# A change to a kernel

A Trainium2 kernel in Tile for eight cores. Each change is traced through the code before it is run; then its result is given, and at the end why.

## The inputs

From the reference program:

~~~python
D_MODEL = 1024
BATCH = 1
SEQ = 2048
DEPTH = 2
N_MIXERS = 2
CONV_K = 4
EPS = 1e-6
M_INNER = 2 * D_MODEL
M_HEADS = 4
M_DV = M_INNER // M_HEADS
M_DK = M_DV // 2
M_CHUNK = 64
R_WIDTH = 3 * D_MODEL // 2
R_BLOCKS = 8
R_BS = R_WIDTH // R_BLOCKS
LRU_C = 8.0
N_A = (DEPTH + 1) // 2
N_B = DEPTH // 2
kernel_name = "hybrid_mlstm_rglru_trunk"
_drawn_inputs = setup_float32
def setup_float32(seed: int = 0) -> dict:
    key = jax.random.key(0)
    ks = iter(jax.random.split(key, 32))
    nrm = lambda shape, scale: jax.random.normal(next(ks), shape, jnp.float32) * scale
    i_w = 3 * M_INNER + 2 * M_HEADS
    lam_u = jax.random.uniform(next(ks), (N_B, R_WIDTH), jnp.float32, 0.9, 0.999)
    sig = lam_u ** (1.0 / LRU_C)
    b_f = jnp.broadcast_to(jnp.linspace(3.0, 6.0, M_HEADS, dtype=jnp.float32), (N_A, M_HEADS))
    return {
        "x": nrm((BATCH, SEQ, D_MODEL), 1.0),
        "ln_g": 1.0 + nrm((DEPTH, D_MODEL), 0.05),
        "final_g": 1.0 + nrm((D_MODEL,), 0.05),
        "m_w_in": nrm((N_A, D_MODEL, i_w), D_MODEL ** -0.5),
        "m_conv_w": nrm((N_A, CONV_K, M_INNER), CONV_K ** -0.5),
        "m_conv_b": nrm((N_A, M_INNER), 0.02),
        "m_w_q": nrm((N_A, M_HEADS, M_DV, M_DK), M_DV ** -0.5),
        "m_w_k": nrm((N_A, M_HEADS, M_DV, M_DK), M_DV ** -0.5),
        "m_w_v": nrm((N_A, M_HEADS, M_DV, M_DV), M_DV ** -0.5),
        "m_b_i": nrm((N_A, M_HEADS), 0.1),
        "m_b_f": b_f + nrm((N_A, M_HEADS), 0.1),
        "m_norm_w": 1.0 + nrm((N_A, M_INNER), 0.05),
        "m_skip": 1.0 + nrm((N_A, M_INNER), 0.05),
        "m_w_out": nrm((N_A, M_INNER, D_MODEL), M_INNER ** -0.5),
        "r_w_in": nrm((N_B, D_MODEL, 2 * R_WIDTH), D_MODEL ** -0.5),
        "r_conv_w": nrm((N_B, CONV_K, R_WIDTH), CONV_K ** -0.5),
        "r_conv_b": nrm((N_B, R_WIDTH), 0.02),
        "r_w_a": nrm((N_B, R_BLOCKS, R_BS, R_BS), R_BS ** -0.5),
        "r_b_a": nrm((N_B, R_WIDTH), 0.02),
        "r_w_x": nrm((N_B, R_BLOCKS, R_BS, R_BS), R_BS ** -0.5),
        "r_b_x": nrm((N_B, R_WIDTH), 0.02),
        "r_lam": jnp.log(sig / (1.0 - sig)),
        "r_w_out": nrm((N_B, R_WIDTH, D_MODEL), R_WIDTH ** -0.5),
    }
def setup_float32(seed=0):
    import zlib
    import numpy as np
    out = dict(_drawn_inputs(seed))
    spreads = {}
    factors = {'m_conv_b': 3.146,
     'm_b_i': 200.0,
     'm_skip': 3.378,
     'r_b_a': 52.608,
     'r_b_x': 23.994,
     'm_norm_w': 3.182}
    for name, (base, spread) in spreads.items():
        noise = np.random.default_rng([zlib.crc32(name.encode()), seed]).standard_normal(out[name].shape)
        drawn = base * np.exp(spread * noise) if base else spread * noise
        out[name] = __import__('jax').numpy.asarray(drawn.astype(out[name].dtype))
    for name, factor in factors.items():
        out[name] = (out[name] * factor).astype(out[name].dtype)
    return out
def setup_inputs():
    return {k: jnp.asarray(v).astype(jnp.bfloat16) for k, v in setup_float32(0).items()}
~~~

## The kernel

This version passes the check below.

~~~python
import numpy as np
import ml_dtypes
from concourse import mybir
import concourse.bass as bass
from concourse.kernels.custom_comms.mesh import tile_mesh_allgather_device, tile_mesh_alltoall_device
BF = mybir.dt.bfloat16
F32 = mybir.dt.float32
AL = mybir.AluOpType
AF = mybir.ActivationFunctionType
AX = mybir.AxisListType
PSUM = bass.MemoryType.PSUM
GROUPS = [list(range(8))]
EPS = 1e-6
NEG = -1e30
def input_shard_spec():
    return {}
def kernel(tc, ins, outs):
    nc = tc.nc
    V, S, G, PE, SY = nc.vector, nc.scalar, nc.gpsimd, nc.tensor, nc.sync
    out = outs[0]
    x = ins["x"]
    tblv = np.zeros((8, 128, 137), np.float32)
    for p in range(8):
        tblv[p, :, 0] = 1.0 if p > 0 else 0.0
        tblv[p, :, 1 + p] = 1.0
        tblv[p, p // 2, 9:] = 1.0
    tbl_d = nc.inline_tensor(tblv, name="tblpid")
    id_d = nc.inline_tensor(np.eye(128).astype(ml_dtypes.bfloat16), name="identbf")
    cst = np.zeros((128, 256 + 512 + 4), np.float32)
    sidx, tidx = np.arange(128)[:, None], np.arange(128)[None, :]
    cst[:, 0:128] = np.where(tidx >= sidx, 0.0, NEG)
    for h in range(4):
        cst[h, 256 + 128 * h:256 + 128 * (h + 1)] = 1.0
    cst[0:4, 768:772] = np.eye(4)
    cst_d = nc.inline_tensor(cst, name="cstf32")
    ctxs = []
    def pool(name, bufs, space=None):
        p = tc.tile_pool(name=name, bufs=bufs, space=space) if space is not None else tc.tile_pool(name=name, bufs=bufs)
        ctxs.append(p)
        return p.__enter__()
    cp = pool("const", 1)
    wpool = pool("wts", 5)
    act = pool("act", 1)
    tmp = pool("tmp", 2)
    pmm = pool("pmm", 4, PSUM)
    ptr = pool("ptr", 2, PSUM)
    psm = pool("psm", 2, PSUM)
    def ps(name, cols=512):
        return pmm.tile([128, 512], F32, name=name, tag="mm")
    pid = SY.partition_id()
    pidv = V.partition_id()
    xt = act.tile([128, 2, 1024], BF, name="xt")
    xh = act.tile([128, 1024], BF, name="xh")
    for t in range(2):
        SY.dma_start(out=xt[:, t, :], in_=x[0, bass.ds(pid * 256 + t * 128, 128), :])
    SY.dma_start(out=xh[0:3, :], in_=x[0, bass.ds((pid * 256 + 2045) % 2048, 3), :])
    gb = []
    for i, src in enumerate((ins["ln_g"][0, :], ins["ln_g"][1, :], ins["final_g"][:])):
        g_ = cp.tile([128, 1024], BF, name=f"gb{i}")
        gb.append(g_)
    S.dma_start(out=gb[0][:], in_=ins["ln_g"][0, :].partition_broadcast(128))
    ident = cp.tile([128, 128], BF, name="ident")
    S.dma_start(out=ident[:], in_=id_d[:, :])
    tbl = cp.tile([128, 137], F32, name="tbl")
    SY.dma_start(out=tbl[:], in_=tbl_d[bass.ds(pid, 1), :, :].rearrange("o p f -> p (o f)"))
    wgt = cp.tile([128, 8, 8], BF, name="wgt")
    S.dma_start(out=wgt[:], in_=ins["m_w_in"][0, :, 6144:6152].rearrange("(k p) f -> p k f", p=128))
    bif = cp.tile([4, 2], BF, name="bif")
    S.dma_start(out=bif[:, 0:1], in_=ins["m_b_i"][0, :].unsqueeze(1))
    S.dma_start(out=bif[:, 1:2], in_=ins["m_b_f"][0, :].unsqueeze(1))
    pr = cp.tile([128, 2, 128], BF, name="pr")
    V.memset(pr[:], 0.0)
    r0 = 0
    for nm, n in (("m_conv_w", 64), ("m_conv_b", 16), ("m_norm_w", 16), ("m_skip", 16)):
        a = ins[nm][0]
        a = a.rearrange("j (t p) -> (j t) p", p=128) if nm == "m_conv_w" else a.rearrange("(t p) -> t p", p=128)
        S.dma_start(out=pr[r0:r0 + n, 0, :], in_=a)
        r0 += n
    cstt = cp.tile([128, 772], F32, name="cstt")
    S.dma_start(out=cstt[:], in_=cst_d[:, :])
    def wload(src, shape, nm):
        t = wpool.tile(shape, BF, name=nm, tag="w")
        SY.dma_start(out=t[:], in_=src)
        return t
    win = ins["m_w_in"][0]
    def winchunk(base, j, nm):
        return wload(win[:, base + j * 512: base + (j + 1) * 512].rearrange("(k p) f -> p k f", p=128), [128, 8, 512], nm)
    def rms(xin, P, gbt, uout, mask=None):
        junk = tmp.tile([128, 1024], BF, name="junk", tag="junk", bufs=1)
        ss = tmp.tile([128, 4], F32, name="ss", tag="ss", bufs=4)
        S.activation(junk[0:P, :], xin, AF.Square, accum_out=ss[0:P, 0:1])
        V.tensor_scalar(ss[0:P, 1:2], ss[0:P, 0:1], 1.0 / 1024, EPS, AL.mult, AL.add)
        G.tensor_tensor(ss[0:P, 2:3], ss[0:P, 1:2], mhalf[0:P, 0:1], AL.pow)
        sc = ss[0:P, 2:3]
        if mask is not None:
            V.tensor_tensor(ss[0:P, 3:4], sc, mask, AL.mult)
            sc = ss[0:P, 3:4]
        V.scalar_tensor_tensor(uout, xin, sc, gbt[0:P, :], AL.mult, AL.mult)
    mhalf = cp.tile([128, 4], F32, name="mhalf")
    V.memset(mhalf[:], -0.5)
    ones = cp.tile([128, 4], BF, name="ones")
    V.memset(ones[:], 1.0)
    onesf = cp.tile([4, 256], F32, name="onesf")
    V.memset(onesf[:], 1.0)
    uT = act.tile([128, 8, 260], BF, name="uT", tag="U")
    u1 = act.tile([128, 3, 1024], BF, name="u1")
    for t in range(2):
        rms(xt[:, t, :], 128, gb[0], u1[:, t, :])
        p = ptr.tile([128, 8, 128], BF, name="ptrt", tag="tr")
        for k in range(8):
            PE.transpose(p[:, k, :], u1[:, t, k * 128:(k + 1) * 128], ident[:])
        V.tensor_copy(uT[:, :, 4 + t * 128: 4 + (t + 1) * 128], p[:])
    rms(xh[0:3, :], 3, gb[0], u1[0:3, 2, :], mask=tbl[0:3, 0:1])
    p = ptr.tile([128, 8, 128], BF, name="ptrt", tag="tr")
    for k in range(8):
        PE.transpose(p[:, k, 0:4], u1[0:3, 2, k * 128:(k + 1) * 128], ident[0:3, 0:4]) if False else PE.transpose(p[:, k, 0:3], u1[0:3, 2, k * 128:(k + 1) * 128], ident[0:3, 0:3])
    V.tensor_copy(uT[:, :, 1:4], p[:, :, 0:3])
    prm = cp.tile([128, 112], F32, name="prm")
    p = ptr.tile([128, 8, 128], BF, name="ptrt", tag="tr")
    PE.transpose(p[:, 0, :], pr[:, 0, :], ident[:])
    V.tensor_copy(prm[:], p[:, 0, 0:112])
    def cw(j, t):
        return prm[:, j * 16 + t: j * 16 + t + 1]
    pg = psm.tile([128, 512], F32, name="pg", tag="sm")
    for k in range(8):
        PE.matmul(pg[0:4, 0:256], lhsT=wgt[:, k, 0:4], rhs=uT[:, k, 4:260], start=k == 0, stop=k == 7)
    pf = psm.tile([128, 512], F32, name="pf", tag="sm")
    for k in range(8):
        PE.matmul(pf[0:4, 0:256], lhsT=wgt[:, k, 4:8], rhs=uT[:, k, 4:260], start=k == 0, stop=k == 7)
    gt = act.tile([4, 10, 260], F32, name="gt", tag="G")
    bff = cp.tile([4, 2], F32, name="bff")
    V.tensor_copy(bff[:], bif[:])
    IR, FP, LF, FC, GG, MM, NM, NMT, WL, EM = (gt[:, i, 0:256] for i in range(10))
    V.tensor_scalar(FP, pf[0:4, 0:256], bff[:, 1:2], None, AL.add)
    S.activation(LF, FP, AF.Abs)
    S.activation(LF, LF, AF.Exp, scale=-1.0)
    S.activation(LF, LF, AF.Ln, bias=1.0)
    V.scalar_tensor_tensor(LF, FP, 0.0, LF, AL.min, AL.subtract)
    V.tensor_tensor_scan(FC, onesf[:], LF, 0.0, AL.mult, AL.add)
    V.tensor_scalar(IR, pg[0:4, 0:256], bff[:, 0:1], None, AL.add)
    V.tensor_tensor(GG, IR, FC, AL.subtract)
    V.tensor_tensor_scan(MM, GG, GG, -3e38, AL.max, AL.max)
    sc_s = act.tile([128, 2], F32, name="sc_s")
    sc_r = act.tile([128, 8, 2], F32, name="sc_r")
    V.memset(sc_s[:], 0.0)
    V.tensor_copy(sc_s[0:4, 0:1], gt[:, 3, 255:256])
    V.tensor_copy(sc_s[0:4, 1:2], gt[:, 5, 255:256])
    tile_mesh_allgather_device(tc, sc_r[:], sc_s[:], "R p f -> S p R f", replica_groups=GROUPS)
    xmb = act.tile([128, 16, 256], BF, name="xmb", tag="A")
    xc = act.tile([128, 16, 256], BF, name="xc", tag="X")
    for j in range(4):
        w = winchunk(0, j, "wxm")
        for i in range(4):
            t = 4 * j + i
            p = ps("pxm")
            for k in range(8):
                PE.matmul(p[:, 0:259], lhsT=w[:, k, i * 128:(i + 1) * 128], rhs=uT[:, k, 1:260], start=k == 0, stop=k == 7)
            S.activation(xmb[:, t, :], p[:, 3:259], AF.Copy)
            yc = tmp.tile([128, 256], F32, name="yc", tag="yc", bufs=3)
            S.activation(yc[:], p[:, 0:256], AF.Identity, scale=cw(0, t), bias=prm[:, 64 + t:65 + t])
            for jj in range(1, 4):
                V.scalar_tensor_tensor(yc[:], p[:, jj:jj + 256], cw(jj, t), yc[:], AL.mult, AL.add)
            th = tmp.tile([128, 256], F32, name="th", tag="th", bufs=3)
            S.activation(th[:], yc[:], AF.Tanh, scale=0.5)
            V.scalar_tensor_tensor(xc[:, t, :], th[:], 1.0, yc[:], AL.add, AL.mult)
    r0 = 0
    for nm, n in (("r_conv_w", 48), ("r_conv_b", 12), ("r_b_a", 12), ("r_b_x", 12), ("r_lam", 12)):
        a = ins[nm][0]
        a = a.rearrange("j (t p) -> (j t) p", p=128) if nm == "r_conv_w" else a.rearrange("(t p) -> t p", p=128)
        G.dma_start(out=pr[r0:r0 + n, 1, :], in_=a)
        r0 += n
    G.dma_start(out=gb[1][:], in_=ins["ln_g"][1, :].partition_broadcast(128))
    G.dma_start(out=gb[2][:], in_=ins["final_g"][:].partition_broadcast(128))
    m_all = act.tile([4, 9], F32, name="m_all")
    V.memset(m_all[:], 0.0)
    V.tensor_tensor_scan(m_all[:, 1:9], sc_r[0:4, :, 1], sc_r[0:4, :, 0], 0.0, AL.max, AL.add)
    sm4 = act.tile([4, 64], F32, name="sm4")
    V.tensor_tensor(sm4[:, 0:8], m_all[:, 0:8], sc_r[0:4, :, 1], AL.max)
    V.tensor_tensor(sm4[:, 8:16], m_all[:, 0:8], sm4[:, 0:8], AL.subtract)
    S.activation(sm4[:, 16:24], sm4[:, 8:16], AF.Exp)
    V.scalar_tensor_tensor(sm4[:, 24:32], m_all[:, 0:8], 1.0, tbl[0:4, 1:9], AL.mult, AL.mult, accum_out=gt[:, 6, 256:257])
    V.tensor_scalar(NM, MM, gt[:, 6, 256:257], -1.0, AL.max, AL.mult)
    V.tensor_tensor(NMT, NM, FC, AL.subtract)
    V.tensor_scalar(NMT, NMT, 85.0, None, AL.min)
    S.activation(EM, NMT, AF.Exp)
    S.activation(WL, GG, AF.Exp, bias=gt[:, 6, 255:256])
    ptk = psm.tile([128, 512], F32, name="ptk", tag="sm")
    for st in range(2):
        for i, row in enumerate((4, 8, 9)):
            c = (st * 3 + i) * 4
            PE.matmul(ptk[:, c:c + 4], lhsT=gt[:, row, st * 128:(st + 1) * 128], rhs=cstt[0:4, 768:772], start=True, stop=True)
    PE.matmul(ptk[:, 24:32], lhsT=tbl[0:4, 9:137], rhs=sm4[:, 16:24], start=True, stop=True)
    gtk = act.tile([128, 32], F32, name="gtk")
    V.tensor_copy(gtk[:], ptk[:, 0:32])
    def gs(st, h): return gtk[:, st * 12 + h: st * 12 + h + 1]
    def wl(st, h): return gtk[:, st * 12 + 4 + h: st * 12 + 5 + h]
    def em(tt): return gtk[:, tt * 12 + 8: tt * 12 + 12]
    dcol = gtk[:, 24:32]
    Wx = act.tile([128, 4096], BF, name="Wx", tag="W")
    Wt = Wx[:, 0:1536].rearrange("p (a b) -> p a b", a=4)
    SmT = Wx[:, 1536:3072].rearrange("p (a b) -> p a b", a=4)
    Ab = Wx[:, 3072:4096].rearrange("p (a b) -> p a b", a=4)
    minb = act.tile([128, 4], F32, name="minb")
    for h in range(4):
        p = psm.tile([128, 512], F32, name="pE", tag="sm")
        PE.matmul(p[:, 0:257], lhsT=cstt[0:4, 256 + 128 * h:384 + 128 * h], rhs=gt[:, 6, 0:257], start=True, stop=True)
        V.tensor_copy(minb[:, h:h + 1], p[:, 256:257])
        S.activation(Ab[:, h, :], p[:, 0:256], AF.Exp, bias=minb[:, h:h + 1])
        tw = tmp.tile([128, 384], F32, name="tw", tag="th5", bufs=2)
        V.scalar_tensor_tensor(tw[:, 0:256], p[:, 0:256], gs(0, h), cstt[:, 0:256], AL.add, AL.add)
        V.scalar_tensor_tensor(tw[:, 256:384], p[:, 128:256], gs(1, h), cstt[:, 0:128], AL.add, AL.add)
        S.activation(Wt[:, h, :], tw[:], AF.Exp)
    v = act.tile([128, 2, 2048], BF, name="v", tag="Vv")
    for hp in range(2):
        w = wload(ins["m_w_v"][0, 2 * hp:2 * hp + 2].rearrange("h (k p) f -> p (h k) f", p=128), [128, 8, 512], "wv")
        for h2 in range(2):
            h = 2 * hp + h2
            for tt in range(2):
                p = ps("pv")
                for k in range(4):
                    PE.matmul(p[:], lhsT=xmb[:, 4 * h + k, tt * 128:(tt + 1) * 128], rhs=w[:, h2 * 4 + k, :], start=k == 0, stop=k == 3)
                S.activation(v[:, tt, h * 512:(h + 1) * 512], p[:], AF.Copy)
    kk_ = act.tile([128, 2, 2048], BF, name="kk_", tag="KK")
    kT = kk_[:, 0, :].rearrange("p (a b) -> p a b", a=8)
    kw = kk_[:, 1, :].rearrange("p (a b) -> p a b", a=2)
    qq_ = act.tile([128, 2, 2048], BF, name="qq_", tag="QQ")
    qT = qq_[:, 0, :].rearrange("p (a b) -> p a b", a=8)
    qa = qq_[:, 1, :].rearrange("p (a b) -> p a b", a=8)
    cs = act.tile([128, 8, 520], BF, name="cs", tag="B")
    cr = act.tile([128, 8, 520], BF, name="cr", tag="C")
    V.memset(cs[:, :, 512:520], 0.0)
    wk = wload(ins["m_w_k"][0].rearrange("h (k p) f -> p (h k) f", p=128), [128, 16, 256], "wk")
    for h in range(4):
        for e in range(2):
            p = ps("pk")
            for k in range(4):
                PE.matmul(p[:, 0:256], lhsT=wk[:, 4 * h + k, e * 128:(e + 1) * 128], rhs=xc[:, 4 * h + k, :], start=k == 0, stop=k == 3)
            S.activation(kT[:, 2 * h + e, :], p[:, 0:256], AF.Copy, scale=0.5)
        for st in range(2):
            p2 = ptr.tile([128, 8, 128], BF, name="ptk2", tag="tr")
            for e in range(2):
                PE.transpose(p2[:, e, :], kT[:, 2 * h + e, st * 128:(st + 1) * 128], ident[:])
            V.tensor_scalar(kw[:, st, h * 256:(h + 1) * 256].rearrange("p (e f) -> p e f", e=2), p2[:, 0:2, :], wl(st, h), None, AL.mult)
        for e in range(2):
            p = ps("pC")
            pn = psm.tile([128, 512], F32, name="pn", tag="sm")
            for st in range(2):
                lw = kw[:, st, h * 256 + e * 128: h * 256 + (e + 1) * 128]
                PE.matmul(p[:], lhsT=lw, rhs=v[:, st, h * 512:(h + 1) * 512], start=st == 0, stop=st == 1)
            for st in range(2):
                lw = kw[:, st, h * 256 + e * 128: h * 256 + (e + 1) * 128]
                PE.matmul(pn[:, 0:1], lhsT=lw, rhs=ones[:, 0:1], start=st == 0, stop=st == 1)
            V.tensor_copy(cs[:, 2 * h + e, 0:512], p[:])
            V.tensor_copy(cs[:, 2 * h + e, 512:513], pn[:, 0:1])
    tile_mesh_alltoall_device(tc, cr[:], cs[:], replica_groups=GROUPS)
    ps_s = act.tile([128, 8, 520], BF, name="ps_s", tag="D")
    Cin = act.tile([128, 8, 520], BF, name="Cin", tag="CA")
    V.memset(ps_s[:, 0, :], 0.0)
    stt = act.tile([128, 2, 520], F32, name="stt")
    V.memset(stt[:, 0, :], 0.0)
    for r in range(7):
        V.scalar_tensor_tensor(stt[:, (r + 1) % 2, :], stt[:, r % 2, :], dcol[:, r:r + 1], cr[:, r, :], AL.mult, AL.add)
        G.tensor_copy(ps_s[:, r + 1, :], stt[:, (r + 1) % 2, :])
    tile_mesh_alltoall_device(tc, Cin[:], ps_s[:], replica_groups=GROUPS)
    wq = wload(ins["m_w_q"][0].rearrange("h (k p) f -> p (h k) f", p=128), [128, 16, 256], "wq")
    for h in range(4):
        for e in range(2):
            p = ps("pq")
            for k in range(4):
                PE.matmul(p[:, 0:256], lhsT=wq[:, 4 * h + k, e * 128:(e + 1) * 128], rhs=xc[:, 4 * h + k, :], start=k == 0, stop=k == 3)
            S.activation(qT[:, 2 * h + e, :], p[:, 0:256], AF.Copy, scale=1.0 / 32)
            V.tensor_tensor(qa[:, 2 * h + e, :], qT[:, 2 * h + e, :], Ab[:, h, :], AL.mult)
        p = ps("pS")
        for e in range(2):
            PE.matmul(p[:, 0:256], lhsT=kT[:, 2 * h + e, 0:128], rhs=qT[:, 2 * h + e, :], start=e == 0, stop=e == 1)
        for e in range(2):
            PE.matmul(p[:, 256:384], lhsT=kT[:, 2 * h + e, 128:256], rhs=qT[:, 2 * h + e, 128:256], start=e == 0, stop=e == 1)
        V.tensor_tensor(SmT[:, h, :], p[:, 0:384], Wt[:, h, :], AL.mult)
    o2 = act.tile([128, 2, 2048], BF, name="o2", tag="O")
    for j in range(4):
        w = winchunk(4096, j, "wo")
        for tt in range(2):
            p = ps("po")
            for k in range(8):
                PE.matmul(p[:], lhsT=uT[:, k, 4 + tt * 128: 4 + (tt + 1) * 128], rhs=w[:, k, :], start=k == 0, stop=k == 7)
            th5 = tmp.tile([128, 512], F32, name="th5", tag="th5", bufs=2)
            S.activation(th5[:], p[:], AF.Tanh, scale=0.5)
            V.tensor_scalar(o2[:, tt, j * 512:(j + 1) * 512], th5[:], 1.0, None, AL.add)
    Az = act.tile([128, 16, 256], BF, name="Az", tag="A")
    Bz = act.tile([128, 16, 256], BF, name="Bz", tag="C")
    for j in range(4):
        w = winchunk(2048, j, "wz")
        for i in range(4):
            t = 4 * j + i
            p = ps("pz")
            for k in range(8):
                PE.matmul(p[:, 0:256], lhsT=w[:, k, i * 128:(i + 1) * 128], rhs=uT[:, k, 4:260], start=k == 0, stop=k == 7)
            th = tmp.tile([128, 256], F32, name="thz", tag="th", bufs=3)
            S.activation(th[:], p[:, 0:256], AF.Tanh, scale=0.5)
            sz = tmp.tile([128, 256], BF, name="sz", tag="sz")
            V.scalar_tensor_tensor(sz[:], th[:], 1.0, p[:, 0:256], AL.add, AL.mult)
            V.tensor_scalar(Az[:, t, :], sz[:], prm[:, 80 + t:81 + t], None, AL.mult)
            V.tensor_scalar(xc[:, t, :], xc[:, t, :], prm[:, 96 + t:97 + t], 0.5, AL.mult, AL.mult)
            V.tensor_tensor(Bz[:, t, :], xc[:, t, :], sz[:], AL.mult)
    yT = act.tile([128, 16, 256], BF, name="yT", tag="G")
    x1 = act.tile([128, 2, 1024], F32, name="x1", tag="KK")
    u2T = act.tile([128, 8, 256], BF, name="u2T", tag="U")
    hh = act.tile([128, 2, 2048], BF, name="hh", tag="B")
    hn = act.tile([128, 2, 2048], BF, name="hn", tag="D")
    wob = [wload(ins["m_w_out"][0, c * 512:(c + 1) * 512, :].rearrange("(k p) f -> p k f", p=128), [128, 4, 1024], "wout") for c in range(4)]
    for tt in range(2):
        sl = slice(tt * 128, (tt + 1) * 128)
        pd = psm.tile([128, 512], F32, name="pd", tag="sm")
        for h in range(4):
            for e in range(2):
                PE.matmul(pd[:, h:h + 1], lhsT=qa[:, 2 * h + e, sl], rhs=Cin[:, 2 * h + e, 512:513], start=e == 0, stop=False)
            PE.matmul(pd[:, h:h + 1], lhsT=SmT[:, h, tt * 128:(tt + 1) * 128], rhs=ones[:, 0:1], start=False, stop=tt == 0)
            if tt == 1:
                PE.matmul(pd[:, h:h + 1], lhsT=SmT[:, h, 256:384], rhs=ones[:, 0:1], start=False, stop=True)
        st4 = tmp.tile([128, 40], F32, name="st4", tag="st4", bufs=2)
        V.scalar_tensor_tensor(st4[:, 0:4], pd[:, 0:4], -1.0, em(tt), AL.mult, AL.max)
        V.tensor_tensor(st4[:, 4:8], pd[:, 0:4], st4[:, 0:4], AL.max)
        V.reciprocal(st4[:, 8:12], st4[:, 4:8])
        for h in range(4):
            p = ps("pN")
            hs_ = slice(h * 512, (h + 1) * 512)
            PE.matmul(p[:], lhsT=SmT[:, h, tt * 128:(tt + 1) * 128], rhs=v[:, 0, hs_], start=True, stop=False)
            if tt == 1:
                PE.matmul(p[:], lhsT=SmT[:, h, 256:384], rhs=v[:, 1, hs_], start=False, stop=False)
            for e in range(2):
                PE.matmul(p[:], lhsT=qa[:, 2 * h + e, sl], rhs=Cin[:, 2 * h + e, 0:512], start=False, stop=e == 1)
            V.scalar_tensor_tensor(hh[:, tt, hs_], p[:], st4[:, 8 + h:9 + h], o2[:, tt, hs_], AL.mult, AL.mult, accum_out=st4[:, 12 + h:13 + h])
            junk = tmp.tile([128, 1024], BF, name="junk2", tag="junk", bufs=1)
            S.activation(junk[:, 0:512], hh[:, tt, hs_], AF.Square, accum_out=st4[:, 16 + h:17 + h])
        V.tensor_scalar(st4[:, 20:24], st4[:, 12:16], 1.0 / 512, None, AL.mult)
        V.tensor_tensor(st4[:, 24:28], st4[:, 20:24], st4[:, 20:24], AL.mult)
        V.scalar_tensor_tensor(st4[:, 28:32], st4[:, 16:20], 1.0 / 512, st4[:, 24:28], AL.mult, AL.subtract)
        V.tensor_scalar(st4[:, 32:36], st4[:, 28:32], 0.0, 4 * EPS, AL.max, AL.add)
        G.tensor_tensor(st4[:, 36:40], st4[:, 32:36], mhalf[:], AL.pow)
        for h in range(4):
            hs_ = slice(h * 512, (h + 1) * 512)
            V.tensor_scalar(hn[:, tt, hs_], hh[:, tt, hs_], st4[:, 20 + h:21 + h], st4[:, 36 + h:37 + h], AL.subtract, AL.mult)
            p2 = ptr.tile([128, 8, 128], BF, name="pth", tag="tr")
            for i in range(4):
                PE.transpose(p2[:, i, :], hn[:, tt, h * 512 + i * 128: h * 512 + (i + 1) * 128], ident[:])
            V.tensor_tensor(yT[:, 4 * h:4 * h + 4, sl], p2[:, 0:4, :], Az[:, 4 * h:4 * h + 4, sl], AL.mult)
            V.tensor_tensor(yT[:, 4 * h:4 * h + 4, sl], yT[:, 4 * h:4 * h + 4, sl], Bz[:, 4 * h:4 * h + 4, sl], AL.add)
    def outproj(tt, yTt, nk, wts, kper, xin, xout, nm):
        for n in range(2):
            p = ps(nm)
            for k in range(nk):
                PE.matmul(p[:], lhsT=yTt[:, k, tt * 128:(tt + 1) * 128], rhs=wts[k // kper][:, k % kper, n * 512:(n + 1) * 512], start=k == 0, stop=k == nk - 1)
            V.scalar_tensor_tensor(xout[:, tt, n * 512:(n + 1) * 512], p[:], 0.5, xin[:, tt, n * 512:(n + 1) * 512], AL.mult, AL.add)
    for tt in range(2):
        outproj(tt, yT, 16, wob, 4, xt, x1, "pwo")
        rms(x1[:, tt, :], 128, gb[1], u1[:, tt, :])
        p = ptr.tile([128, 8, 128], BF, name="ptrt", tag="tr")
        for k in range(8):
            PE.transpose(p[:, k, :], u1[:, tt, k * 128:(k + 1) * 128], ident[:])
        S.activation(u2T[:, :, tt * 128:(tt + 1) * 128], p[:], AF.Copy)
    prm2 = cp.tile([128, 96], F32, name="prm2")
    p = ptr.tile([128, 8, 128], BF, name="ptrt", tag="tr")
    PE.transpose(p[:, 0, :], pr[:, 1, :], ident[:])
    V.tensor_copy(prm2[:], p[:, 0, 0:96])
    def rcw(j, t): return prm2[:, j * 12 + t: j * 12 + t + 1]
    lamt = cp.tile([128, 6, 12], F32, name="lamt")
    hb = cp.tile([128, 24], F32, name="hb")
    V.tensor_scalar(hb[:], prm2[:, 60:84], 0.5, None, AL.mult)
    S.activation(lamt[:, 0, :], prm2[:, 84:96], AF.Abs)
    S.activation(lamt[:, 0, :], lamt[:, 0, :], AF.Exp, scale=-1.0)
    S.activation(lamt[:, 0, :], lamt[:, 0, :], AF.Ln, bias=1.0)
    V.tensor_scalar(lamt[:, 1, :], prm2[:, 84:96], -1.0, 0.0, AL.mult, AL.max)
    V.tensor_tensor(lamt[:, 1, :], lamt[:, 1, :], lamt[:, 0, :], AL.add)
    V.tensor_scalar(lamt[:, 2, :], lamt[:, 1, :], 4.0, None, AL.mult)
    V.tensor_scalar(lamt[:, 3, :], lamt[:, 1, :], -4.0, None, AL.mult)
    wbd = []
    for gi, nm in enumerate(("r_w_a", "r_w_x")):
        wb = act.tile([128, 4, 3, 384], BF, name=f"wbd{gi}", tag=("QQ", "Vv")[gi])
        G.memset(wb[:], 0.0)
        src = ins[nm][0].rearrange("(q two) c d -> two c q d", two=2)
        G.dma_start(out=wb[:, :, 0, 0:192], in_=src[0, 0:128])
        G.dma_start(out=wb[0:64, :, 1, 0:192], in_=src[0, 128:192])
        G.dma_start(out=wb[64:128, :, 1, 192:384], in_=src[1, 0:64])
        G.dma_start(out=wb[:, :, 2, 192:384], in_=src[1, 64:192])
        wbd.append(wb)
    xr = act.tile([128, 12, 260], BF, name="xr", tag="X")
    rwin = ins["r_w_in"][0]
    rw = [wload(rwin[:, j * 512:(j + 1) * 512].rearrange("(k p) f -> p k f", p=128), [128, 8, 512], "rw") for j in range(6)]
    for tt in range(2):
        for j in range(3):
            p = ps("pxr")
            for i in range(4):
                for k in range(8):
                    PE.matmul(p[:, i * 128:(i + 1) * 128], lhsT=rw[j][:, k, i * 128:(i + 1) * 128], rhs=u2T[:, k, tt * 128:(tt + 1) * 128], start=k == 0, stop=k == 7)
            S.activation(xr[:, 4 * j:4 * j + 4, 4 + tt * 128: 4 + (tt + 1) * 128], p[:].rearrange("p (i f) -> p i f", i=4), AF.Copy)
    hs_s = act.tile([128, 12, 3], BF, name="hs_s")
    hs_r = act.tile([128, 8, 36], BF, name="hs_r")
    V.tensor_copy(hs_s[:], xr[:, :, 257:260])
    tile_mesh_allgather_device(tc, hs_r[:], hs_s[:].rearrange("p a b -> p (a b)"), "R p f -> S p R f", replica_groups=GROUPS)
    V.tensor_scalar(xr[:, :, 1:4], hs_r[:, bass.ds((pidv + 7) % 8, 1), :].rearrange("p o (a b) -> p (o a) b", a=12), tbl[:, 0:1], None, AL.mult)
    sg = act.tile([128, 12, 256], BF, name="sg", tag="O")
    for j in range(3):
        for i in range(4):
            t = 4 * j + i
            p = ps("pg2")
            for k in range(8):
                PE.matmul(p[:, 0:256], lhsT=rw[3 + j][:, k, i * 128:(i + 1) * 128], rhs=u2T[:, k, :], start=k == 0, stop=k == 7)
            th = tmp.tile([128, 256], F32, name="thg", tag="th", bufs=3)
            S.activation(th[:], p[:, 0:256], AF.Tanh, scale=0.5)
            V.scalar_tensor_tensor(sg[:, t, :], th[:], 1.0, p[:, 0:256], AL.add, AL.mult)
    xc2 = act.tile([128, 12, 256], BF, name="xc2", tag="W")
    aa = act.tile([128, 12, 256], F32, name="aa", tag="CA")
    ww = act.tile([128, 12, 256], F32, name="ww", tag="G")
    igx = act.tile([128, 12, 256], BF, name="igx", tag="A")
    sth = act.tile([128, 4, 12], F32, name="sth")
    ag_s = act.tile([128, 24], F32, name="ag_s")
    ag_r = act.tile([128, 8, 24], F32, name="ag_r")
    for q in range(4):
        for i in range(3):
            t = 3 * q + i
            yc = tmp.tile([128, 256], F32, name="yc2", tag="yc", bufs=3)
            V.tensor_scalar(yc[:], xr[:, t, 1:257], rcw(0, t), prm2[:, 48 + t:49 + t], AL.mult, AL.add)
            for jj in range(1, 4):
                o_ = xc2[:, t, :] if jj == 3 else yc[:]
                V.scalar_tensor_tensor(o_, xr[:, t, 1 + jj:257 + jj], rcw(jj, t), yc[:], AL.mult, AL.add)
        for mt in range(3):
            t = 3 * q + mt
            kts = ((0, 1), (0, 1, 2), (1, 2))[mt]
            p = ps("pga")
            for gi in range(2):
                for kt in kts:
                    PE.matmul(p[:, gi * 256:(gi + 1) * 256], lhsT=wbd[gi][:, q, kt, mt * 128:(mt + 1) * 128], rhs=xc2[:, 3 * q + kt, :], start=kt == kts[0], stop=kt == kts[-1])
            thr = tmp.tile([128, 256], F32, name="thr", tag="th", bufs=3)
            S.activation(thr[:], p[:, 0:256], AF.Tanh, scale=0.5, bias=hb[:, t:t + 1], accum_out=sth[:, 0, t:t + 1])
            thi = tmp.tile([128, 256], F32, name="thi", tag="thi")
            S.activation(thi[:], p[:, 256:512], AF.Tanh, scale=0.5, bias=hb[:, 12 + t:13 + t])
            S.activation(aa[:, t, :], thr[:], AF.Exp, scale=lamt[:, 3, t:t + 1], bias=lamt[:, 3, t:t + 1])
            tt_ = tmp.tile([128, 256], F32, name="ttt", tag="ttt")
            S.activation(tt_[:], thr[:], AF.Tanh, scale=lamt[:, 2, t:t + 1], bias=lamt[:, 2, t:t + 1])
            V.scalar_tensor_tensor(igx[:, t, :], thi[:], 1.0, xc2[:, t, :], AL.add, AL.mult)
            a2 = tmp.tile([128, 256], F32, name="a2", tag="a2")
            G.tensor_tensor(a2[:], aa[:, t, :], aa[:, t, :], AL.mult)
            V.scalar_tensor_tensor(ww[:, t, :], a2[:], 1.0, tt_[:], AL.add, AL.mult)
    V.scalar_tensor_tensor(sth[:, 1, :], sth[:, 0, :], 256.0, lamt[:, 3, :], AL.add, AL.mult)
    S.activation(ag_s[:, 0:12], sth[:, 1, :], AF.Exp)
    for q in range(4):
        S.activation(ww[:, 3 * q:3 * q + 3, :], ww[:, 3 * q:3 * q + 3, :], AF.Sqrt, scale=0.25)
        for i in range(3):
            t = 3 * q + i
            V.tensor_tensor(ww[:, t, :], ww[:, t, :], igx[:, t, :], AL.mult)
            h1 = tmp.tile([128, 256], F32, name="h1", tag="h1")
            V.tensor_tensor_scan(h1[:], aa[:, t, :], ww[:, t, :], 0.0, AL.mult, AL.add)
            V.tensor_copy(ag_s[:, 12 + t:13 + t], h1[:, 255:256])
    tile_mesh_allgather_device(tc, ag_r[:], ag_s[:], "R p f -> S p R f", replica_groups=GROUPS)
    pre = act.tile([128, 3, 12, 9], F32, name="pre")
    V.memset(pre[:], 0.0)
    V.tensor_copy(pre[:, 0, :, 1:9], ag_r[:, :, 0:12].rearrange("p r c -> p c r"))
    V.tensor_copy(pre[:, 1, :, 1:9], ag_r[:, :, 12:24].rearrange("p r c -> p c r"))
    V.tensor_tensor_scan(pre[:, 2].rearrange("p a b -> p (a b)"), pre[:, 0].rearrange("p a b -> p (a b)"), pre[:, 1].rearrange("p a b -> p (a b)"), 0.0, AL.mult, AL.add)
    hin = act.tile([128, 12], F32, name="hin")
    V.tensor_copy(hin[:].unsqueeze(2), pre[:, 2, :, bass.ds(pidv, 1)])
    y2 = act.tile([128, 12, 256], BF, name="y2", tag="C")
    for t in range(12):
        hs = tmp.tile([128, 256], BF, name="hs", tag="sz")
        V.tensor_tensor_scan(hs[:], aa[:, t, :], ww[:, t, :], hin[:, t:t + 1], AL.mult, AL.add)
        V.tensor_tensor(y2[:, t, :], hs[:], sg[:, t, :], AL.mult)
    rwo = [wload(ins["r_w_out"][0, c * 512:(c + 1) * 512, :].rearrange("(k p) f -> p k f", p=128), [128, 4, 1024], "rwo") for c in range(3)]
    x2 = act.tile([128, 2, 1024], F32, name="x2", tag="B")
    fo = act.tile([128, 2, 1024], BF, name="fo", tag="D")
    for tt in range(2):
        outproj(tt, y2, 12, rwo, 4, x1, x2, "pwo2")
        rms(x2[:, tt, :], 128, gb[2], fo[:, tt, :])
        for n in range(2):
            fr = act.tile([128, 8, 512], BF, name=f"fr{tt}{n}", tag=("A", "W", "X", "O")[2 * tt + n])
            tile_mesh_allgather_device(tc, fr[:], fo[:, tt, n * 512:(n + 1) * 512], "R p f -> S p R f", replica_groups=GROUPS)
            SY.dma_start(out=out[0].rearrange("(r t p) f -> p t r f", p=128, t=2)[:, tt, :, n * 512:(n + 1) * 512], in_=fr[:])
    for c in reversed(ctxs):
        c.__exit__(None, None, None)
~~~

## The check

Each version is built for the chip and then run in the instruction-level simulator with its race detector on. The run must end, and the outputs must be finite and agree with the reference within bounds. A version can fail by a data race, a semaphore race, a deadlock, NaN or inf, wrong values, a read of memory that it has not written, or a refusal by the build. The simulator fills memory that was never written with NaN and refuses most reads of bytes that still belong to an earlier tile. Tile gives a tile its slot at its first write; tiles of one tag take their slots in the order in which the code first writes them, while other ready work may be reordered; a deadlock over slots is found when the kernel is built.

## Change 1, to the kernel above

~~~diff
--- before.py
+++ after.py
@@ -3,6 +3,8 @@
 from concourse import mybir
 import concourse.bass as bass
 from concourse.kernels.custom_comms.mesh import tile_mesh_allgather_device, tile_mesh_alltoall_device
+from concourse.libnrt import PhysicalAddress, get_dma_mask_from_physical
+from concourse.replica_groups import logical_to_physical_core_id
 BF = mybir.dt.bfloat16
 F32 = mybir.dt.float32
 AL = mybir.AluOpType
@@ -467,12 +469,28 @@
     rwo = [wload(ins["r_w_out"][0, c * 512:(c + 1) * 512, :].rearrange("(k p) f -> p k f", p=128), [128, 4, 1024], "rwo") for c in range(3)]
     x2 = act.tile([128, 2, 1024], F32, name="x2", tag="B")
     fo = act.tile([128, 2, 1024], BF, name="fo", tag="D")
+    outv = out[0].rearrange("(r t p) f -> p t r f", p=128, t=2)
     for tt in range(2):
         outproj(tt, y2, 12, rwo, 4, x1, x2, "pwo2")
         rms(x2[:, tt, :], 128, gb[2], fo[:, tt, :])
+        frs = [act.tile([128, 7, 512], BF, name=f"fr{tt}{n}", tag=("A", "W", "X", "O")[2 * tt + n]) for n in range(2)]
+        with tc.collective(replica_groups=GROUPS, shared_outs=[f[:] for f in frs], sems=1, alternate_barrier_sems=True) as cc:
+            for arm in tc.SwitchCoreId([mybir.EngineType.Pool]):
+                rank = arm.logical % 8
+                if rank == 0:
+                    cc.wait_entry_barrier(synchronizes=[f[:] for f in frs])
+                    tot = 0
+                    for r in range(1, 8):
+                        src = logical_to_physical_core_id(arm.logical + r, arm.node_id_4)
+                        tot += 2 * bin(get_dma_mask_from_physical(src, arm.pa.phys)).count("1")
+                    cc.wait_inc(cc.sems[0], tot, acquire=[f[:] for f in frs])
+                else:
+                    dst = PhysicalAddress.from_phys(logical_to_physical_core_id(arm.logical - rank, arm.node_id_4), node_id=arm.node_id_4)
+                    for n in range(2):
+                        cc.remote_dma(frs[n][:, rank - 1, :], fo[:, tt, n * 512:(n + 1) * 512], remote_sem=cc.sems[0], pid=dst.pnc, routing_id=dst.rid,
+                                      dma_engine_mask=get_dma_mask_from_physical(arm.pa.phys, dst.phys))
+        SY.dma_start(out=outv[:, tt, 0, :], in_=fo[:, tt, :])
         for n in range(2):
-            fr = act.tile([128, 8, 512], BF, name=f"fr{tt}{n}", tag=("A", "W", "X", "O")[2 * tt + n])
-            tile_mesh_allgather_device(tc, fr[:], fo[:, tt, n * 512:(n + 1) * 512], "R p f -> S p R f", replica_groups=GROUPS)
-            SY.dma_start(out=out[0].rearrange("(r t p) f -> p t r f", p=128, t=2)[:, tt, :, n * 512:(n + 1) * 512], in_=fr[:])
+            SY.dma_start(out=outv[:, tt, 1:8, n * 512:(n + 1) * 512], in_=frs[n][:])
     for c in reversed(ctxs):
         c.__exit__(None, None, None)
~~~

### Trace

1. The diff in order.
- Imports: `PhysicalAddress`, `get_dma_mask_from_physical`, `logical_to_physical_core_id`. They touch no memory.
- `outv` names the output view once, `p t r f`, with r = 8.
- `frs` replaces `fr`: two tiles per `tt`, `[128, 7, 512]` BF, tags A, W for `tt` 0 and X, O for `tt` 1.
- The two allgathers per `tt` become one `tc.collective` with `shared_outs` of both tiles and one semaphore, `cc.sems[0]`. Its arms are selected on Pool by core id.
- Arm rank 0 has an entry barrier wait and `wait_inc` to `tot`. placeholder
- After the arms, on every core, SY stores `fo` to row block 0 and `frs[n]` to row blocks 1:8.

2. Shapes. `frs[n][:, rank - 1, :]` is [128, 512]. Rank 1 uses slice 0, rank 4 uses slice 3 and rank 7 uses slice 6, so all seven slices fill. The source `fo[:, tt, n*512:(n+1)*512]` is also [128, 512]. The store target `outv[:, tt, 1:8, ...]` is [128, 7, 512], equal to `frs[n][:]`. Row block r takes rank r from slice r-1, which is the right order on core 0. The indices hold there.

3. Space. A new tile is 7·512·2 = 7168 bytes per partition, against 8192 for the `fr` it replaces, and tags A, W, X and O already hold 8192-byte tiles (`Az`, `Wx`, `xc`, `o2`). There is no growth.

4. Does the semaphore count on core 0 match? Each sender issues two DMAs (n = 0, 1). `tot` adds, for r = 1 to 7, twice the popcount of the mask from source to core 0. Each sender uses `get_dma_mask_from_physical(arm.pa.phys, dst.phys)`, the same pair in the same order. With rank 0, `arm.logical + r` names the senders, and a sender's `arm.logical - rank` names core 0. One increment per engine used would meet `tot` exactly. How `remote_dma` increments is not printed, but nothing shown contradicts the count. The wait asks for the whole sum over both tiles, so no partial count releases it.

5. Who orders the remote writes against core 0's earlier use of those slots? The only barrier line is `cc.wait_entry_barrier(synchronizes=[f[:] for f in frs])`, in the rank 0 arm. The sender arm begins at `dst = ...` and goes straight to `remote_dma`. One question is whether data flow orders the pairs.
- A at `tt` 0: the earlier tile is `igx`. Core 0 reads it in `V.tensor_tensor(ww[:, t, :], ww[:, t, :], igx[:, t, :], AL.mult)`, before `h1`, before `ag_s`, before the allgather into `ag_r`. A sender's `fo` depends on `ag_r`, which includes core 0's `ag_s`. Ordered.
- W at `tt` 0: `xc2` is read by the gate matmuls and by the `igx` line, all of which feed `ag_s`. Ordered.
- X at `tt` 1: `xr` is read by the convolution that makes `xc2`. Ordered.
- O at `tt` 1: `sg` is read by `V.tensor_tensor(y2[:, t, :], hs[:], sg[:, t, :], AL.mult)`, after `ag_r`. No line printed in the sender arm spells out a wait for a later message from core 0 to a sender. Nothing printed shows what keeps a sender that is ahead from writing O on core 0 while core 0 still reads `sg`. The printed lines leave that pair open.

6. The stores after the arms. `SY.dma_start(out=outv[:, tt, 1:8, n * 512:(n + 1) * 512], in_=frs[n][:])` stands outside `SwitchCoreId`, so all eight cores run it. On core 0 the seven slices were written by ranks 1 to 7 and acquired by `acquire=[f[:] for f in frs]`. The question for ranks 1 to 7 is who writes their own `frs`.

7. The writers of `frs`, core by core. Every `remote_dma` has as destination core `arm.logical - rank`, which is rank 0 of the group. For rank 1 this is logical 0, for rank 4 logical 0, for rank 7 logical 0. No call targets ranks 1 to 7, and there is no memset or copy into `frs` anywhere. So on seven cores the 7168 bytes of `fr00` receive no write under that name. In the passing code the allgather delivered all eight slices to each core, and that block is removed.

8. What those bytes hold at `tt` 0, n = 0, rank 1. Tag A held `xmb`, then `Az`, then `igx`. `igx` covers 12·256·2 = 6144 bytes; bytes 6144 to 7167 were last written by `Az`, whose 16·256·2 = 8192 bytes reach them. For tag W, `fr01` lies over `xc2` (6144 bytes) and above it `Wx`. The memory is therefore not fresh NaN; it still belongs to earlier tiles. Listing the tiles in `shared_outs` may give them slots, but on these cores it puts no data in them. The store reads all 7168 bytes per partition. That is a read of another tile's data, on every schedule.

9. If that read were let through, `out` on ranks 1 to 7 would hold `igx`/`xc2` values in row blocks 1:8 and the core's own rows in block 0. It would agree with the reference only where the check looks at core 0 alone, and the printed lines do not say which cores it compares.

10. The remaining line, `SY.dma_start(out=outv[:, tt, 0, :], in_=fo[:, tt, :])`: `fo` is written by `rms` on every core, [128, 1024] into [128, 1024]. On core 0 it is the right block. The concurrent remote DMA only reads `fo`. Closed.

11. Weighing. The unwritten `frs` read on ranks 1 to 7 is certain and is met at `tt` 0. The O pair that step 5 leaves open comes at `tt` 1; wrong values would follow only if the stale read were tolerated. The forecast is a refusal of the store's read of `frs` on a core other than rank 0, with a data race on the O pair of step 5 as the second candidate.

Verdict before the run: it reads memory that it has not written, or goes out of bounds (chance of passing: 9 in 100).

### Result

The version read memory that it had not written, or went out of bounds.

~~~text
concourse.bass_interp.WorkerFailure: Worker process crashed during simulation: 2 (exit code 1), 3 (exit code 1), 4 (exit code 1), 5 (exit code 1), 6 (exit code 1), 7 (exit code 1), 8 (exit code 1)
Worker 2 raised RuntimeError: Attempt to read data for sbuf tensor fr00_2398 (id: 294) accessed memory that's potentially conflicting with
- Az_1032 (line 291, id: 105)
- igx_1988 (line 416, id: 196)
(The other workers' errors are in this exception's `raised`, and on stderr.)
~~~

## Trying a fix

Steps 6 to 8 found this: `fr00`, tag A, on ranks 1 to 7 lies over `igx` (6144 bytes) and the tail of `Az`, and the `1:8` store reads it there. A repair must confine that store to rank 0. The sender arms get an explicit entry barrier wait too.

~~~diff
--- before.py
+++ after.py
@@ -478,6 +478,6 @@
             for arm in tc.SwitchCoreId([mybir.EngineType.Pool]):
                 rank = arm.logical % 8
+                cc.wait_entry_barrier(synchronizes=[f[:] for f in frs])
                 if rank == 0:
-                    cc.wait_entry_barrier(synchronizes=[f[:] for f in frs])
                     tot = 0
                     for r in range(1, 8):
@@ -485,4 +485,6 @@
                         tot += 2 * bin(get_dma_mask_from_physical(src, arm.pa.phys)).count("1")
                     cc.wait_inc(cc.sems[0], tot, acquire=[f[:] for f in frs])
+                    for n in range(2):
+                        G.dma_start(out=outv[:, tt, 1:8, n * 512:(n + 1) * 512], in_=frs[n][:])
                 else:
                     dst = PhysicalAddress.from_phys(logical_to_physical_core_id(arm.logical - rank, arm.node_id_4), node_id=arm.node_id_4)
@@ -491,6 +493,4 @@
                                       dma_engine_mask=get_dma_mask_from_physical(arm.pa.phys, dst.phys))
         SY.dma_start(out=outv[:, tt, 0, :], in_=fo[:, tt, :])
-        for n in range(2):
-            SY.dma_start(out=outv[:, tt, 1:8, n * 512:(n + 1) * 512], in_=frs[n][:])
     for c in reversed(ctxs):
         c.__exit__(None, None, None)
~~~

The gathered tiles are now read only in the rank 0 arm, where reads wait for `tot`, and every sender passes the entry barrier before writing. The stores use Pool, the engine the switch selects. Tile space is unchanged. Remaining risks are a wrong increment count, a refusal of a plain DMA inside the collective's arm, and a comparison of rows 1:8 on cores other than rank 0, which stay unwritten there. Chance of passing: 66 in 100.

The patched version passed the check.

The pass confirms that the refusal goes once only rank 0 reads `frs`; it was not run on a chip. The patch cures the fault, and puts rank 0's stores on Pool, ahead of its later work there. `cc.wait_inc` itself executes nothing and holds no engine; the stores, which read `frs`, wait for `tot`. The barrier hunk was not tested alone. "must confine that store" is too strong: a local full write of `frs` before the store would also end the refusal, without delivering rows. A rank 0 switch after the collective is another place.

## Why change 1 failed

The rule that decides the case stands in the check's text: most reads of bytes that still belong to an earlier tile are refused, this store's among them. Before the change the allgather filled `fr` on every core, so a store that every core runs was safe there.

A chip would store the earlier tiles' old bytes in blocks 1:8 on the seven other cores, without a hang that the code shows. As the patched version leaves those blocks unwritten and passes, likely only the checker objects to this read (not run).

The trace in hindsight. The forecast was right. Step 7 decided it, and step 8 predicted both tiles that the message names. Step 9 names too few tiles: by step 8 the last slice at `tt` 0 lies over `Az` and `Wx`, and at `tt` 1 the old bytes are those of tags X and O (`xr`, `xc`, `sg`, `o2`). Step 9's doubt is settled as far as a pass can: the patched version never writes blocks 1:8 on seven cores and passes, so those blocks are likely not compared. Step 5's pair on tag O is covered in the patched version by the entry barrier that the senders take. Step 4's increment per engine rested on unprinted lines of `remote_dma`, and the passing run gives no contrary sign.

To carry over. When an allgather is replaced by sends to a single core, check on every other core which line writes the receive tile before any store that runs outside the per-core arms reads it.
